# A change to a kernel

A Trainium2 kernel in Tile for eight cores. Each change is traced through the code before it is run; then its result is given, and at the end why.

## The inputs

From the reference program:

~~~python
D_MODEL = 1024
BATCH = 1
SEQ = 256
DEPTH = 1
CHUNK = 64
ROPE_THETA = 10000.0
NORM_EPS = 1e-6
MLA_HEADS = 8
MLA_Q_LORA = 384
MLA_KV_LORA = 256
MLA_NOPE = 128
MLA_ROPE = 64
MLA_V = 128
MLA_QK = MLA_NOPE + MLA_ROPE
MLA_Q_BLOCK = 128
DSA_HEADS = 8
DSA_HEAD_DIM = 128
IDX_HEADS = 8
IDX_HEAD_DIM = 64
IDX_ROPE = 32
DSA_TOPK_MAX = 256
DSA_Q_BLOCK = 16
N_BRANCHES = 2
IN_SPLIT_SIZES = (
    MLA_Q_LORA,
    MLA_KV_LORA,
    MLA_ROPE,
    3 * DSA_HEADS * DSA_HEAD_DIM,
    IDX_HEADS * IDX_HEAD_DIM,
    IDX_HEAD_DIM,
    IDX_HEADS,
    N_BRANCHES * D_MODEL,
)
D_IN = (MLA_Q_LORA + MLA_KV_LORA + MLA_ROPE + 3 * DSA_HEADS * DSA_HEAD_DIM
        + IDX_HEADS * IDX_HEAD_DIM + IDX_HEAD_DIM + IDX_HEADS + N_BRANCHES * D_MODEL)
N_EXPERTS = 32
MOE_TOP_K = 4
D_EXPERT = 1024
SWIGLU_LIMIT = 7.0
SWIGLU_ALPHA = 1.702
MOE_BLOCK = 128
kernel_name = "hybrid_mla_dsa_gated_moe_block"
_drawn_inputs = setup_float32
def setup_float32(seed: int = 0) -> dict:
    key = jax.random.key(0)
    ks = jax.random.split(key, 20)
    def w(k, shape, fan_in):
        return jax.random.normal(k, shape, jnp.float32) * (fan_in ** -0.5)
    def gain(k, shape):
        return 1.0 + 0.05 * jax.random.normal(k, shape, jnp.float32)
    def bias(k, shape, scale=0.01):
        return scale * jax.random.normal(k, shape, jnp.float32)
    L = DEPTH
    return {
        "x": jax.random.normal(ks[0], (BATCH, SEQ, D_MODEL), jnp.float32),
        "norm_attn_g": gain(ks[1], (L, D_MODEL)),
        "w_in": w(ks[2], (L, D_MODEL, D_IN), D_MODEL),
        "q_lora_g": gain(ks[3], (L, MLA_Q_LORA)),
        "kv_lora_g": gain(ks[4], (L, MLA_KV_LORA)),
        "w_uq": w(ks[5], (L, MLA_Q_LORA, MLA_HEADS * MLA_QK), MLA_Q_LORA),
        "w_uk": w(ks[6], (L, MLA_KV_LORA, MLA_HEADS * MLA_NOPE), MLA_KV_LORA),
        "w_uv": w(ks[7], (L, MLA_KV_LORA, MLA_HEADS * MLA_V), MLA_KV_LORA),
        "w_o_mla": w(ks[8], (L, MLA_HEADS * MLA_V, D_MODEL), MLA_HEADS * MLA_V),
        "w_o_dsa": w(ks[9], (L, DSA_HEADS * DSA_HEAD_DIM, D_MODEL), DSA_HEADS * DSA_HEAD_DIM),
        "b_gate": bias(ks[10], (L, N_BRANCHES * D_MODEL), 0.1),
        "w_out": w(ks[11], (L, D_MODEL, D_MODEL), D_MODEL),
        "norm_ffn_g": gain(ks[12], (L, D_MODEL)),
        "w_router": w(ks[13], (L, D_MODEL, N_EXPERTS), D_MODEL),
        "b_router": bias(ks[14], (L, N_EXPERTS)),
        "w_gate_up": w(ks[15], (L, N_EXPERTS, D_MODEL, 2 * D_EXPERT), D_MODEL),
        "b_gate_up": bias(ks[16], (L, N_EXPERTS, 2 * D_EXPERT)),
        "w_down": w(ks[17], (L, N_EXPERTS, D_EXPERT, D_MODEL), D_EXPERT),
        "b_down": bias(ks[18], (L, N_EXPERTS, D_MODEL)),
        "norm_final_g": gain(ks[19], (D_MODEL,)),
    }
def setup_float32(seed=0):
    import zlib
    import numpy as np
    out = dict(_drawn_inputs(seed))
    spreads = {}
    factors = {'q_lora_g': 2.893, 'b_gate_up': 8.0, 'b_down': 8.0}
    for name, (base, spread) in spreads.items():
        noise = np.random.default_rng([zlib.crc32(name.encode()), seed]).standard_normal(out[name].shape)
        drawn = base * np.exp(spread * noise) if base else spread * noise
        out[name] = __import__('jax').numpy.asarray(drawn.astype(out[name].dtype))
    for name, factor in factors.items():
        out[name] = (out[name] * factor).astype(out[name].dtype)
    return out
def setup_inputs():
    return {k: jnp.asarray(v).astype(jnp.bfloat16) for k, v in setup_float32(0).items()}
~~~

## The kernel

This version passes the check below. Parts that the changes do not touch are left out, as marked.

~~~python
import numpy as np
import ml_dtypes
import concourse.bass as bass
import concourse.tile as tile
from concourse import mybir
BF = mybir.dt.bfloat16
F32 = mybir.dt.float32
F16 = mybir.dt.float16
AF = mybir.ActivationFunctionType
OP = mybir.AluOpType
AX = mybir.AxisListType
G8 = [list(range(8))]
C8 = ("core_a", "core_b", "hbm")
EPS = 1e-6
NEG_MASK = -1e30
REPL = -3e38
OFF = -1e9
CAP = 64
NPS = 5
DEPTH = 4
MAGIC = float(0x5F3759DF - (1 << 22))
NSLOT = 28
# ... lines 23 to 36 left out
def _tables():
    def cs(rot, rows):
        half = rot // 2
        inv = (10000.0 ** (-np.arange(half, dtype=np.float32) / half)).astype(np.float32)
        ang = np.arange(256, dtype=np.float32)[None, :] * inv[:, None]
        c = np.ones((rows, 256), np.float32)
        s = np.zeros((rows, 256), np.float32)
        c[:half] = np.cos(ang)
        c[half:rot] = np.cos(ang)
        s[:half] = np.sin(ang)
        s[half:rot] = np.sin(ang)
        return c, s
    def perm(rot, rows):
        half = rot // 2
        m = np.zeros((rows, rows), np.float32)
        for i in range(half):
            m[i + half, i] = -1.0
            m[i, i + half] = 1.0
        return m
    ident = np.eye(128, dtype=np.float32)
# ... lines 57 to 66 left out
    iota = np.tile(np.concatenate([np.arange(64), np.arange(64)])[None].astype(np.float32), (128, 1))
# ... lines 68 to 78 left out
def kernel(tc, ins, outs):
    nc = tc.nc
    pe, act, dve, pool_e, sp = nc.tensor, nc.scalar, nc.vector, nc.gpsimd, nc.sync
    SYNC = mybir.DependencyInfo(mybir.DependencyClass.Sync, mybir.DependencyReason.DATA)
# ... lines 83 to 92 left out
    with contextlib.ExitStack() as st:
        cp = st.enter_context(tc.sbuf_pool(name="keep", bufs=1))
        def T(shape, dt, name):
            return cp.tile(shape, dt, name=name)
# ... lines 97 to 100 left out
        PW = 196
# ... lines 102 to 108 left out
        bufs = [ex1, ex2, ex3, ob_all, xg_all]
        cc = st.enter_context(tc.collective(replica_groups=G8, shared_outs=[b[:] for b in bufs], sems=12))
        sem_i = [0]
        def bcast(dst, src, **kw):
            s = cc.sems[sem_i[0]]
            sem_i[0] += 1
            inc = cc.remote_dma_broadcast_einops(dst, src, remote_sem=s, **kw)
            cc.wait_inc(s, inc, acquire=[dst])
        epst = T([128, 1], F32, "epst")
        dve.memset(epst[:], EPS)
        lnw = T([128, 1], F32, "lnw")
        act.activation(lnw[:], epst[:], AF.Tanh)
        def newton(eng, tl, y, half, tmp):
            I32 = mybir.dt.int32
            if eng is pool_e:
# ... lines 124 to 129 left out
                return
            eng.tensor_scalar(y.bitcast(I32), half.bitcast(I32), -0.5, MAGIC, op0=OP.mult, op1=OP.add)
            for _ in range(2):
                eng.tensor_tensor(tmp, y, y, op=OP.mult)
                eng.tensor_tensor(tmp, tmp, half, op=OP.mult)
                eng.scalar_tensor_tensor(y, tmp, -1.5, y, op0=OP.add, op1=OP.mult)
        wpool = st.enter_context(tc.sbuf_pool(name="wstream", bufs=NSLOT))
        b1_cm = tc.sbuf_pool(name="b1", bufs=1)
        b1 = b1_cm.__enter__()
        a_cm = tc.sbuf_pool(name="pa_", bufs=1)
        ap0 = a_cm.__enter__()
        def B(shape, dt, name):
            return b1.tile(shape, dt, name=name)
        def A(shape, dt, name):
            return ap0.tile(shape, dt, name=name)
        def wcols(c0, n):
            return w_in[:, c0:c0 + n].rearrange("(k p) n -> p k n", p=128)
        def wdyn(base, n):
            return w_in[:, bass.ds(pid * n + base, n)].rearrange("(k p) n -> p k n", p=128)
        stream = []
        WP = []
        def throttle(d):
            if len(stream) >= DEPTH:
                tc.add_manual_dep(d.ins, stream[-DEPTH].ins.name, SYNC, reason="throttle")
            stream.append(d)
        xt = [A([128, 1024], BF, f"x{t}") for t in range(2)]
        ident_t = T([128, 128], BF, "ident")
        ident = ident_t[:]
        ga8 = B([8, 128], BF, "ga8")
        wI = A([128, 8, 136], BF, "wI")
# ... lines 160 to 167 left out
        act.dma_start(out=xt[1][:], in_=x_d[128:256, :])
        sp.dma_start(out=ident, in_=id_d[:, :])
        act.dma_start(out=ga8[:], in_=ins["norm_attn_g"][0].rearrange("(k p) -> k p", p=128))
        sp.dma_start(out=wI[:, :, 0:64], in_=wdyn(3776, 64))
# ... lines 172 to 183 left out
        NCL = 128 + 128 + 64 + 256 * 4
# ... lines 185 to 187 left out
        def cut(n):
            o[0] += n
            return cl[:, o[0] - n:o[0]]
# ... lines 191 to 220 left out
        def load_piece(i):
            e, j = divmod(i, 12)
            w = wpool.tile([128, 2048], BF, tag="w", name=f"w{i}")
            if j < 8:
                c0 = (j % 2) * 1024 + (j // 2) * 256
                src = ins["w_gate_up"][0, e][:, c0:c0 + 256].rearrange("(k p) n -> p k n", p=128)
                dst = w[:].rearrange("p (k n) -> p k n", k=8)
            elif e == 3:
                c0 = (j - 8) * 256
                src = ins["w_down"][0, e][:, c0:c0 + 256].rearrange("(k p) n -> p k n", p=128)
                dst = w[:].rearrange("p (k n) -> p k n", k=8)
            else:
                r0 = (j - 8) * 256
                src = ins["w_down"][0, e][r0:r0 + 256, :].rearrange("(k p) n -> p k n", p=128)
                dst = w[:].rearrange("p (k n) -> p k n", k=2)
            m = dst.shape[1] // 2
            for i in range(2):
                throttle(sp.dma_start(out=dst[:, i * m:(i + 1) * m], in_=src[:, i * m:(i + 1) * m]))
            WP.append(dst)
        for i in range(NSLOT):
            load_piece(i)
# ... lines 242 to 270 left out
        with tc.psum_pool(name="ps", bufs=NPS) as pp, tc.psum_pool(name="pst", bufs=2) as pt, tc.psum_pool(name="pw", bufs=1) as pw:
            E = mybir.EngineType
            ms_cm = tc.manual_schedule(engines={E.PE, E.Activation, E.DVE, E.Pool})
            ms_cm.__enter__()
            ap = b1
            wk = tc.sbuf_pool(name="wk", bufs=2)
            wk_cm, wk = wk, wk.__enter__()
            def PS(name, dt=F32, n=512):
                return pp.tile([128, n], dt, tag="mm", name=name)
            warm_ps = pw.tile([128, 512], F32, name="warm")
            def warm(n):
                for _ in range(n):
                    pe.matmul(warm_ps[:], identh, cl[:, 320:832], start=True, stop=True)
            def PT(name):
                return pt.tile([128, 1024], BF, tag="tp", name=name)
            hT = ap0.tile([128, 8, 256], BF, name="hT")
            hL = ap0.tile([128, 8, 256], BF, name="hL")
            xf = [xt[t][:].bitcast(F32) for t in range(2)]
            tI, m1f, m2f = xf[0][:, 0:256], xf[0][:, 256:512], xf[1][:, 0:256]
            rb = ap.tile([128, 256], F32, name="rb")[:]
            hLf = hL[:].rearrange("p a b -> p (a b)").bitcast(F32)
            ss = ap.tile([128, 2], F32, name="ss")
            rs = ap.tile([128, 2], F32, name="rs")
            hms = ap.tile([128, 2], F32, name="hms")
            ntm = ap.tile([128, 2], F32, name="ntm")
            identk = ap.tile([128, 128], F32, name="identk")
            tps = [(PT if i < 2 else (lambda n: PS(n, BF, 1024)))(f"tp{i}") for i in range(4)]
            def xT(k):
                return tps[k // 2][:, k % 2 * 256:(k % 2 + 1) * 256]
            act.activation(hL[:, 4:8, :].rearrange("p a b -> p (a b)"), xt[0][:], AF.Square, accum_out=ss[:, 0:1])
            tg = PS("tg", BF, 1024)
            pe.transpose(tg[:, 0:8], ga8[:], ident[0:8, 0:8])
            dve.tensor_copy(gat[:], tg[:, 0:8])
            dve.scalar_tensor_tensor(hL[:, 0:4, :].rearrange("p a b -> p (a b)"), xt[1][:], 1.0, xt[1][:], op0=OP.mult, op1=OP.mult, accum_out=ss[:, 1:2])
            for k in (0, 2, 4, 6, 1, 3, 5, 7):
                for t in range(2):
                    pe.transpose(xT(k)[:, t * 128:(t + 1) * 128], xt[t][:, k * 128:(k + 1) * 128], ident)
            psI = PS("psI")
            order = [0, 2, 4, 6, 1, 3, 5, 7]
            pool_e.tensor_scalar(hms[:], ss[:], 0.5 / 1024, 0.5 * EPS, op0=OP.mult, op1=OP.add)
            newton(pool_e, ap, rs[:], hms[:], ntm[:])
            for i, k in enumerate(order):
                sl = xT(k)
                act.activation(hT[:, k, :], sl, AF.Copy, scale=gat[:, k:k + 1])
                dve.scalar_tensor_tensor(hL[:, k, :], sl, gat[:, k:k + 1], hT[:, k, :], op0=OP.mult, op1=OP.subtract)
                pe.matmul(psI[:, 0:256], wI[:, k, 0:128], hT[:, k, :], start=(i == 0), stop=False)
                if i:
                    j = order[i - 1]
                    pe.matmul(psI[:, 0:256], wI[:, j, 0:128], hL[:, j, :], start=False, stop=False)
                if i == 5:
                    psrs = PS("psrs")
                    for t in range(2):
                        pe.matmul(psrs[:, t * 128:(t + 1) * 128], rs[:, t:t + 1].to_broadcast([128, 128]), identf, start=True, stop=True)
            pe.matmul(psI[:, 0:256], wI[:, 7, 0:128], hL[:, 7, :], start=False, stop=True)
            act.copy(tI, psI[:, 0:256])
            act.copy(rb, psrs[:, 0:256])
            psW = PS("psW")
            def headw(t):
                for k in range(8):
                    pe.matmul(psW[:, t * 8:t * 8 + 8], hT[:, k, t * 128:(t + 1) * 128], wI[:, k, 128:136], start=(k == 0), stop=False)
                    pe.matmul(psW[:, t * 8:t * 8 + 8], hL[:, k, t * 128:(t + 1) * 128], wI[:, k, 128:136], start=False, stop=(k == 7))
            headw(1)
            dve.tensor_tensor(m1f, tI, cosI, op=OP.mult)
            rpI = PS("rpI")
            pe.matmul(rpI[:, 0:256], permI, tI, start=True, stop=True)
            headw(0)
            dve.tensor_tensor(m2f, rpI[:, 0:256], sinI, op=OP.mult)
            dve.tensor_tensor(m1f, m1f, m2f, op=OP.add)
            qi = ap.tile([128, 256], BF, name="qi")
            act.copy(qi[0:64, :], m1f[0:64, :])
            dve.tensor_tensor(m2f[64:128, :], m1f[64:128, :], rb[64:128, :], op=OP.mult)
            dve.tensor_tensor(qi[64:128, :], m1f[0:64, :], qi[0:64, :], op=OP.subtract)
            bcast(qi_all[:], qi[:], repeat="R p f -> S p R f")
            widx = ap.tile([128, 2, 8], F32, name="widx")
            dve.tensor_copy(widx[:], psW[:, 0:16].rearrange("p (t r) -> p t r", t=2))
            hN = hT[:].bitcast(F16)
            def norm_h(ks):
                for k in ks:
                    dve.scalar_tensor_tensor(hN[:, k, :], xT(k), gat[:, k:k + 1], rb, op0=OP.mult, op1=OP.mult)
            kih = ap.tile([128, 256], BF, name="kih")
            kil = ap.tile([128, 256], BF, name="kil")
            act.copy(kih[64:128, :], m2f[64:128, :])
            act.copy(kih[0:64, :], m2f[64:128, :])
            norm_h(order[0:2])
            dve.tensor_tensor(kil[64:128, :], m2f[64:128, :], kih[64:128, :], op=OP.subtract)
            act.copy(kil[0:64, :], kil[64:128, :])
            norm_h(order[2:8])
            def proj(ps, w, m, part=slice(0, 8)):
                for i, k in list(enumerate(order))[part]:
                    pe.matmul(ps[0:m, 0:256], w(k), hN[:, k, :], start=(i == 0), stop=(i == 7))
            def across(src, idf, name):
                ps = PS(name)
                for t in range(2):
                    pe.matmul(ps[:, t * 128:(t + 1) * 128], src[:, t:t + 1].to_broadcast([128, 128]), idf, start=True, stop=True)
                return ps
            pool_e.tensor_copy(identk[:], identf)
            pool_e.tensor_copy(sumsel[96:98, 0:1], identh[96:98, 96:97])
            pool_e.tensor_copy(sumsel[96:98, 1:2], identh[96:98, 97:98])
            work = [ap.tile([128, 128], F32, name="work0"), ap.tile([128, 256], F32, name="work1")]
            rls = [cf[:, 256:768], xf[0], hLf[:, 0:512], hLf[:, 512:1024]]
            def raw(t, r0, n, rl):
                nk = 128 * (t + 1)
                ps = PS("psi")
                for i in range(n):
                    dst = ps[:, i * nk:(i + 1) * nk]
                    pe.matmul(dst, qi_all[:, r0 + i, t * 128:(t + 1) * 128], kih[:, 0:nk], start=True, stop=False)
                    pe.matmul(dst, qi_all[:, r0 + i, t * 128:(t + 1) * 128], kil[:, 0:nk], start=False, stop=True)
                act.activation(rl, ps[:], AF.Relu)
                return [rl[:, i * nk:(i + 1) * nk] for i in range(n)]
            def accum(g, r1, r0):
                for i in range(4):
                    r = 4 * g + i
                    for t, rl in ((1, r1), (0, r0)):
                        nk = 128 * (t + 1)
                        prev = maskc[:, 256 - nk:256] if r == 0 else work[t][:]
                        dve.scalar_tensor_tensor(work[t][:], rl[i], widx[:, t, r:r + 1], prev, op0=OP.mult, op1=OP.add)
            pool_e.tensor_copy(lgf[:], lg[:])
            psL = PS("psL")
            lsb = ap.tile([98, 256], F16, name="lsb")
            sqL = ap.tile([96, 256], BF, name="sqL")
# ... lines 391 to 396 left out
            psS = PS("psS")
            pe.matmul(psS[0:98, 0:256], blk[:], sqL[:], start=True, stop=True)
            act.copy(lsb[96:98, :], psS[96:98, 0:256])
            bcast(l_all, lsb[:], repeat="R p f -> S p R f")
            r1 += raw(1, 2, 2, rls[1])
# ... lines 402 to 404 left out
            v_d = ap.tile([128, 2, 128], F16, name="v_d")
            qT = ap.tile([128, 256], F16, name="qT")
            kT = ap.tile([128, 256], F16, name="kT")
            krT = ap.tile([64, 256], F16, name="krT")
            def rope(ps, sc, n, perm, cos, sin, dst):
                tt = wk.tile([128, 256], F16, tag="tt", name="tt")
                m1 = wk.tile([128, 256], F16, tag="m1", name="m1")
                m2 = wk.tile([128, 256], F16, tag="m2", name="m2")
                act.activation(tt[0:n, :], ps[0:n, 0:256], AF.Copy, scale=sc)
                pool_e.tensor_tensor(m1[0:n, :], tt[0:n, :], cos, op=OP.mult)
                def fin():
                    rp = PS("rp")
                    pe.matmul(rp[0:n, 0:256], perm, tt[0:n, :], start=True, stop=True)
                    act.copy(m2[0:n, :], rp[0:n, 0:256])
                    pool_e.tensor_tensor(m2[0:n, :], m2[0:n, :], sin, op=OP.mult)
                    pool_e.tensor_tensor(dst, m1[0:n, :], m2[0:n, :], op=OP.add)
                return fin
            psR = PS("psR")
# ... lines 423 to 434 left out
            for t in range(2):
                ps = PS("psV")
                for k in range(8):
                    pe.matmul(ps[:, 0:128], hN[:, k, t * 128:(t + 1) * 128], wV[:, k, :], start=(k == 0), stop=(k == 7))
                act.copy(v_d[:, t, :], ps[:, 0:128])
            f2()
            gts = [ap.tile([128, 256], F32, name=f"gt{j}") for j in range(2)]
            for j in range(2):
                psG = PS("psG")
                proj(psG, lambda k: wG[:, k, j, :], 128)
                act.copy(gts[j][:], psG[:, 0:256])
            wk_cm.__exit__(None, None, None)
            a_cm.__exit__(None, None, None)
            wk_cm = tc.sbuf_pool(name="wk2", bufs=2, reuse_waits="tile")
            wk = wk_cm.__enter__()
            b2_cm = tc.sbuf_pool(name="b2", bufs=1, reuse_waits="tile")
            ap = b2_cm.__enter__()
            m8 = [ap.tile([128, 8, 8], F32, name=f"m8_{t}") for t in range(2)]
            selb = [ap.tile([128, 128 * (t + 1)], BF, name=f"selb{t}") for t in range(2)]
            fill = []
            def rounds(rr):
                for i in rr:
                    for t in (1, 0):
                        dve.max(m8[t][:, i, :], work[t][:])
                        if fill:
                            fill.pop(0)()
                    for t in (1, 0):
                        dve.match_replace(work[t][:], m8[t][:, i, :], work[t][:], REPL)
                        if fill:
                            fill.pop(0)()
            rtok = ap.tile([128, 2, 2], F32, name="rtok")
            hmr = ap.tile([128, 2, 2], F32, name="hmr")
            ntr = ap.tile([128, 2, 2], F32, name="ntr")
            qnT = ap.tile([128, 256], F16, name="qnT")
            knT = ap.tile([128, 256], F16, name="knT")
            qrT = ap.tile([64, 256], F16, name="qrT")
            tqr = ap.tile([64, 256], F16, name="tqr")
            rps = ap.tile([64, 256], F16, name="rps")
            v_m = ap.tile([128, 2, 128], F16, name="v_m")
            rqs = ap.tile([128, 2], F32, name="rqs")
            rkb = ap.tile([128, 256], F32, name="rkb")
            qm1 = ap.tile([64, 256], F16, name="qm1")
            qm2 = ap.tile([64, 256], F16, name="qm2")
# ... lines 478 to 483 left out
            for r in range(8):
                pe.matmul(psqr[0:64, 0:256], wuq[:, r, 128:192], l_all[0:48, r, :], start=(r == 0), stop=(r == 7))
            act.copy(tqr[:], psqr[0:64, 0:256])
            pskn = PS("pskn")
            for r in range(8):
                pe.matmul(pskn[:, 0:256], wukv[64:96, r, 0, :], l_all[64:96, r, :], start=(r == 0), stop=(r == 7))
            rp = PS("qr")
            pe.matmul(rp[0:64, 0:256], permM[0:64, :], tqr[:], start=True, stop=True)
            psqn = PS("psqn")
            for r in range(8):
                pe.matmul(psqn[:, 0:256], wuq[:, r, 0:128], l_all[0:48, r, :], start=(r == 0), stop=(r == 7))
            pool_e.tensor_tensor(qm1[:], tqr[:], cosM[0:64, :], op=OP.mult)
            act.copy(rps[:], rp[0:64, 0:256])
            pool_e.tensor_tensor(qm2[:], rps[:], sinM[0:64, :], op=OP.mult)
            pool_e.tensor_tensor(qrT[:], qm1[:], qm2[:], op=OP.add)
            act.copy(qnT[:], psqn[:, 0:256])
            rounds(range(0, 3))
            y, hf, tm = rtok[:], hmr[:], ntr[:]
            I32 = mybir.dt.int32
            def scale_sum(j, n):
                return lambda: dve.tensor_scalar(hmr[:, j, :], pv[:, j, :], 0.5 / n, 0.5 * EPS, op0=OP.mult, op1=OP.add)
            fill += [scale_sum(0, 384), scale_sum(1, 256),
                     lambda: dve.tensor_scalar(y.bitcast(I32), hf.bitcast(I32), -0.5, MAGIC, op0=OP.mult, op1=OP.add)]
            for _ in range(2):
                fill += [lambda: dve.tensor_tensor(tm, y, y, op=OP.mult),
                         lambda: dve.tensor_tensor(tm, tm, hf, op=OP.mult),
                         lambda: dve.scalar_tensor_tensor(y, tm, -1.5, y, op0=OP.add, op1=OP.mult)]
            rounds(range(3, 5))
            while fill:
                fill.pop(0)()
            dve.tensor_scalar(rqs[:], rtok[:, 0, :], 192.0 ** -0.5, None, op0=OP.mult)
            psrb = across(rtok[:, 1, :], identk[:], "psrb")
            act.copy(rkb[:], psrb[:, 0:256])
            for t in range(2):
                ps = PS("psvm")
# ... lines 519 to 524 left out
            class Attend:
                def __init__(self, scores, v, name, scale=None):
                    self.scores, self.v, self.name, self.scale = scores, v, name, scale
                    self.oT = ap.tile([128, 256], F16, name=f"oT{name}")
                    self.st = [None, None]
                def top(self, t):
# ... lines 531 to 534 left out
                    nm = ap.tile([128, 1], F32, name="nm" + nme)
                    dve.tensor_reduce(nm[:], ps[:, 0:nk], axis=AX.X, op=OP.max, negate=True)
                    sc = 1.0
                    if self.scale is not None:
                        sc = self.scale[:, t:t + 1]
                        dve.tensor_tensor(nm[:], nm[:], sc, op=OP.mult)
                    p = ap.tile([128, 256], F16, name="p" + nme)
                    rsum = ap.tile([128, 1], F32, name="rsum" + nme)
                    act.activation(p[:, 0:nk], ps[:, 0:nk], AF.Exp, bias=nm[:], scale=sc, accum_out=rsum[:])
                    self.st[t] = (p, rsum)
                def norm(self, t):
                    nk = 128 * (t + 1)
                    nme = f"{self.name}{t}"
                    p, rsum = self.st[t]
                    ri = ap.tile([128, 1], F32, name="ri" + nme)
                    dve.reciprocal(ri[:], rsum[:])
                    dve.tensor_scalar(p[:, 0:nk], p[:, 0:nk], ri[:], None, op0=OP.mult)
                def out(self, t):
                    nk = 128 * (t + 1)
                    p, _ = self.st[t]
                    tp = PT("tpp")[:].bitcast(F16)
                    for kt in range(t + 1):
                        pe.transpose(tp[:, kt * 128:(kt + 1) * 128], p[:, kt * 128:(kt + 1) * 128], identh)
                    pT = ap.tile([128, 256], F16, name=f"pT{self.name}{t}")
                    act.copy(pT[:, 0:nk], tp[:, 0:nk])
                    po = PS("po")
                    for kt in range(t + 1):
                        pe.matmul(po[:, 0:128], self.v[:, kt, :], pT[:, kt * 128:(kt + 1) * 128], start=(kt == 0), stop=(kt == t))
                    act.copy(self.oT[:, t * 128:(t + 1) * 128], po[:, 0:128])
            def s_mla(t, ps, nk):
                pe.matmul(ps, qnT[:, t * 128:(t + 1) * 128], knT[:, 0:nk], start=True, stop=False)
                pe.matmul(ps, qrT[:, t * 128:(t + 1) * 128], krT[:, 0:nk], start=False, stop=False)
                pe.matmul(ps, ident, maskc[:, 256 - nk:256], start=False, stop=True)
            def s_dsa(t, ps, nk):
                pe.matmul(ps, qT[:, t * 128:(t + 1) * 128], kT[:, 0:nk], start=True, stop=False)
                pe.matmul(ps, ident, selb[t][:], start=False, stop=True)
            ma = Attend(s_mla, v_m, "a", scale=rqs)
            da = Attend(s_dsa, v_d, "b")
# ... lines 573 to 586 left out
            tg2 = PT("tg2")
            pe.transpose(tg2[:, 0:128], stg[:], ident)
            da.norm(0)
            da.out(0)
            bcast(ob_all[:], da.oT[:], repeat="R (a j) f -> S (R a) j f", sizes={"j": 8})
            act.activation(bgf[:], tg2[:, 72:74], AF.Copy, scale=0.5)
            act.copy(gownf[:], tg2[:, 74:75])
            for j in range(2):
                act.activation(gts[j][:], gts[j][:], AF.Tanh, scale=0.5, bias=bgf[:, j:j + 1])
            pool_e.tensor_scalar(wrf[:], wr[:], gownf[:], None, op0=OP.mult)
            xcT = ap.tile([128, 256], F32, name="xcT")
            tpx = PT("tpx")
            for t in range(2):
                pe.transpose(tpx[:, t * 128:(t + 1) * 128], xc[:, t, :], ident)
            act.copy(xcT[:], tpx[:, 0:256])
            act.copy(gfn[:], tg2[:, 0:8])
            tv = tg2[:, 8:72].rearrange("p (e j) -> p e j", e=4)
            act.copy(bguf[:, :, 0:8], tv[:, :, 0:8])
            act.activation(bguf[:, :, 8:16], tv[:, :, 8:16], AF.Copy, bias=1.0)
            warm(4)
            us = [ap.tile([128, 256], F32, name=f"u{j}") for j in range(2)]
            for j, (w, src) in enumerate(((woa, oa_all), (wob, ob_all))):
                ps = PS("psy")
                for r in range(8):
                    pe.matmul(ps[:, 0:256], w[:, r, :], src[:, r, :], start=(r == 0), stop=(r == 7))
                warm(10 if j == 0 else 16)
                dve.scalar_tensor_tensor(us[j][:], gts[j][:], 1.0, ps[:, 0:256], op0=OP.add, op1=OP.mult)
            mgT = ap.tile([128, 256], F16, name="mgT")
            dve.tensor_tensor(mgT[:], us[0][:], us[1][:], op=OP.add)
            bcast(mg_all, mgT[:], repeat="R (a j) f -> S (R a) j f", sizes={"j": 8})
            pay = ap.tile([128, 2, PW], BF, name="pay")
            hi, lo = pay[:, :, 128:161], pay[:, :, 162:195]
            stat = ap.tile([128, 2], F32, name="stat")
# ... lines 620 to 624 left out
            x2T = ap.tile([128, 256], F32, name="x2T")
            dve.scalar_tensor_tensor(x2T[:], psT[:, 0:256], 0.5, xcT[:], op0=OP.mult, op1=OP.add)
            psl = PS("psl")
            for t in range(2):
                ps = PS("psx2")
                for r in range(8):
                    pe.matmul(ps[:, 0:128], mg_all[:, r, t * 128:(t + 1) * 128], wou[:, r, :], start=(r == 0), stop=(r == 7))
                dve.scalar_tensor_tensor(pay[:, t, 0:128], ps[:, 0:128], 0.5, xc[:, t, :], op0=OP.mult, op1=OP.add)
                jk = wk.tile([128, 256], BF, tag="tt", name="jk")
                act.activation(jk[:, 0:128], pay[:, t, 0:128], AF.Square, accum_out=stat[:, t:t + 1])
            for t in range(2):
                pe.matmul(psl[:, t * 32:(t + 1) * 32], x2T[:, t * 128:(t + 1) * 128], wrf[:], start=True, stop=True)
            warm(16)
            plv = psl[:, 0:64].rearrange("p (t e) -> p t e", t=2)
            act.copy(hi[:, :, 0:32], plv)
            dve.tensor_copy(hi[:, :, 32], stat[:])
            dve.tensor_tensor(lo[:, :, 32], stat[:], hi[:, :, 32], op=OP.subtract)
            dve.tensor_tensor(lo[:, :, 0:32], plv, hi[:, :, 0:32], op=OP.subtract)
            bcast(xg_all[:], pay[:], repeat="R p t f -> S p R t f")
            pool_e.tensor_copy(blk4[:].rearrange("p (q m) -> p q m", q=4), selc4.unsqueeze(1).to_broadcast([128, 4, 32]))
            for e in range(4):
                pool_e.tensor_scalar(onesrow[:, e, :], ident[:, e:e + 1].to_broadcast([128, CAP]), 2.0, None, op0=OP.mult)
            ewide = ap.tile([128, 384], BF, name="ewide")
            pool_e.memset(ewide[:], 0.0)
            pool_e.tensor_copy(ewide[:, 128:256], ident)
            for t in range(2):
                pool_e.tensor_copy(selres[:, t, :], ewide[:, bass.ds(pid * 32 + 128 * (1 - t), 32)])
            psr = PS("psr")
            for t in range(2):
                for r in range(8):
                    pe.matmul(psr[:, t * 68:(t + 1) * 68], ident, xg_all[:, r, t, 128:196], start=(r == 0), stop=(r == 7))
            warm(12)
            prv = psr[:, 0:136].rearrange("p (t h e) -> p t h e", t=2, h=2)
            red = ap.tile([128, 2, 34], F32, name="red")
            act.copy(red[:], prv[:, :, 0, :])
            dve.tensor_tensor(red[:], red[:], prv[:, :, 1, :], op=OP.add)
            rst = ap.tile([128, 2], F32, name="rst")
            hm2 = ap.tile([128, 2], F32, name="hm2")
            nt2 = ap.tile([128, 2], F32, name="nt2")
            dve.tensor_scalar(hm2[:], red[:, :, 32], 0.5 / 1024, 0.5 * EPS, op0=OP.mult, op1=OP.add)
            newton(dve, ap, rst[:], hm2[:], nt2[:])
            lgt = ap.tile([128, 2, 32], F32, name="lgt")
            wrk = ap.tile([128, 2, 32], F32, name="wrk")
            mx8 = ap.tile([128, 2, 8], F32, name="mx8")
            ex = ap.tile([128, 2, 32], F32, name="ex")
            msk = ap.tile([128, 2, 32], BF, name="msk")
            gte = ap.tile([128, 2, 32], F32, name="gte")
            nmx = ap.tile([128, 2], F32, name="nmx")
            gs = ap.tile([128, 2], F32, name="gs")
            for t in range(2):
                dve.scalar_tensor_tensor(lgt[:, t, :], red[:, t, 0:32], rst[:, t:t + 1], brb, op0=OP.mult, op1=OP.add)
            for t in range(2):
                dve.max(mx8[:, t, :], lgt[:, t, :])
# ... lines 678 to 681 left out
            g4 = cp.tile([128, 2, 4], F32, name="g4")
            m4 = ap.tile([128, 2, 4], BF, name="m4")
            r4 = cp.tile([128, 2, 4], F32, name="r4")
            dve.tensor_copy(m4[:], msk[:, :, bass.ds(pid * 4, 4)])
            psp = PS("psp")
            pe.matmul(psp[:, 0:4], tri, m4[:, 0, :], start=True, stop=True)
            pe.matmul(psp[:, 4:8], ones[:], m4[:, 0, :], start=True, stop=False)
            pe.matmul(psp[:, 4:8], tri, m4[:, 1, :], start=False, stop=True)
            warm(5)
            for t in range(2):
                dve.tensor_scalar(r4[:, t, :], m4[:, t, :], rst[:, t:t + 1], None, op0=OP.mult)
            pos = cp.tile([128, 2, 4], F32, name="pos")
            cnt = cp.tile([128, 4], F32, name="cnt")
            dve.tensor_copy(pos[:], psp[:, 0:8].rearrange("p (t e) -> p t e", t=2))
            for t in range(2):
                pe.matmul(psp[:, 8:12], ones[:], m4[:, t, :], start=(t == 0), stop=(t == 1))
            act.copy(cnt[:], psp[:, 8:12])
            gm = ap.tile([128, 2, 4, CAP], BF, name="gm")
            am = cp.tile([128, 2, 4, 128], BF, name="am")
            for e in range(4):
                for t in range(2):
                    (dve if e < 3 else pool_e).tensor_scalar(gm[:, t, e, :], iota[:, 0:CAP], pos[:, t, e:e + 1], r4[:, t, e:e + 1], op0=OP.is_equal, op1=OP.mult)
            xe = cp.tile([128, 8, 4 * CAP], BF, name="xe")
            for k in range(8):
# ... lines 706 to 708 left out
                if k % 2 == 0:
                    dve.tensor_scalar(xe[:, k, :], ps[:, 0:256], gfn[:, k:k + 1], None, op0=OP.mult)
                else:
                    act.activation(xe[:, k, :], ps[:, 0:256], AF.Copy, scale=gfn[:, k:k + 1])
            I32 = mybir.dt.int32
            npass = cp.tile([128, 8], F32, name="npass")
            nps_i = cp.tile([128, 8], I32, name="nps_i")
            tmp4 = cp.tile([128, 4], F32, name="tmp4")
            pool_e.tensor_scalar(npass[:, 0:4], cnt[:], CAP + 0.5, None, op0=OP.is_gt)
            for i in (2, 3):
                pool_e.tensor_scalar(tmp4[:], cnt[:], i * CAP + 0.5, None, op0=OP.is_gt)
                pool_e.tensor_tensor(npass[:, 0:4], npass[:, 0:4], tmp4[:], op=OP.add)
            pool_e.tensor_tensor(tmp4[:, 0:2], npass[:, 0:2], npass[:, 2:4], op=OP.add)
            pool_e.tensor_tensor(npass[:, 4:5], tmp4[:, 0:1], tmp4[:, 1:2], op=OP.add)
            pool_e.tensor_copy(nps_i[:, 0:5], npass[:, 0:5])
            dve.tensor_scalar(nmx[:], mx8[:, :, 0], -1.0, None, op0=OP.mult)
# ... lines 725 to 727 left out
            gr = ap.tile([128, 2], F32, name="gr")
# ... lines 729 to 731 left out
            cm = cp.tile([128, 4, 256], BF, name="cm")
            for e in range(4):
                for t in range(2):
                    (dve if t == 0 else pool_e).tensor_scalar(am[:, t, e, :], iota, pos[:, t, e:e + 1], g4[:, t, e:e + 1], op0=OP.is_equal, op1=OP.mult)
            ms_cm.__exit__(None, None, None)
            b2_cm.__exit__(None, None, None)
            wk_cm.__exit__(None, None, None)
        b1_cm.__exit__(None, None, None)
        payo_cm = tc.sbuf_pool(name="payo", bufs=1, reuse_waits="tile")
        cp_payo = st.enter_context(payo_cm)
        def glu(hp, e, j, actT, mw):
            gg = mw.tile([128, 4, CAP], BF, tag="gg", name="gg")
            ll = mw.tile([128, 4, CAP], BF, tag="ll", name="ll")
            th = mw.tile([128, 4, CAP], BF, tag="th", name="th")
            dve.tensor_tensor(gg[:], hp[:, 0:4, :], bguf[:, e, j * 4:j * 4 + 4].unsqueeze(2).to_broadcast([128, 4, CAP]), op=OP.add)
            dve.tensor_scalar(gg[:], gg[:], 7.0, None, op0=OP.min)
            dve.tensor_tensor(ll[:], hp[:, 4:8, :], bguf[:, e, 8 + j * 4:12 + j * 4].unsqueeze(2).to_broadcast([128, 4, CAP]), op=OP.add)
            dve.tensor_scalar(ll[:], ll[:], 8.0, -6.0, op0=OP.min, op1=OP.max)
            act.activation(th[:], gg[:], AF.Tanh, scale=0.851)
            if e == 3 and j == 1:
                act.activation(lnw[:], th[:, 0, 0:1], AF.Square)
                act.activation(lnw[:], lnw[:], AF.Sqrt)
            dve.scalar_tensor_tensor(th[:], th[:], 1.0, gg[:], op0=OP.add, op1=OP.mult)
            dve.tensor_tensor(actT[:, j * 4:j * 4 + 4, :], th[:], ll[:], op=OP.mult)
        def permute_cm(dst, src, ne):
            for t in range(2):
                act.copy(dst[:, :, t * 128:(t + 1) * 128].rearrange("p e (s a) -> p e s a", a=16),
                         src.rearrange("p (e s t a) -> p e s t a", e=ne, t=2, a=16)[:, :, :, t, :])
        def overflow(e, tl, psum_h, psum_y, acc, pre, W2):
            dve.tensor_scalar(pos[:, :, e], pos[:, :, e], -float(CAP), None, op0=OP.add)
            for i in range(12):
                if i < 8:
                    c0 = (i % 2) * 1024 + (i // 2) * 256
                    src = ins["w_gate_up"][0, e][:, c0:c0 + 256].rearrange("(k p) n -> p k n", p=128)
                    dst = W2[i][:].rearrange("p (k n) -> p k n", k=8)
                else:
                    src = ins["w_down"][0, e][(i - 8) * 256:(i - 7) * 256, :].rearrange("(k p) n -> p k n", p=128)
                    dst = W2[i][:].rearrange("p (k n) -> p k n", k=2)
                act.dma_start(out=dst, in_=src)
            gmo, amo, xo, cmo, acto, yso = tl
            hp = psum_h
# ... lines 773 to 780 left out
            for t in range(2):
                pe.transpose(tp[:, t * 128:(t + 1) * 128], amo[:, t, :], ident)
            permute_cm(cmo, tp[:, 0:256], 1)
            for j in range(2):
# ... lines 785 to 789 left out
                glu(hp[j], e, j, acto, mwp[0])
            yp = psum_y
            for h in range(2):
                pe.matmul(yp[h * 64:(h + 1) * 64, :], onesrow[:, e, :], bdn[:, h * 512:(h + 1) * 512], start=True, stop=False)
            for i in range(8):
                w = W2[8 + i // 2][:].rearrange("p (k n) -> p k n", k=2)
                for h in range(2):
                    pe.matmul(yp[h * 64:(h + 1) * 64, :], acto[:, i, :], w[:, i % 2, h * 512:(h + 1) * 512], start=False, stop=(i == 7))
            act.copy(yso[:], yp[:])
            for t in range(2):
                for h in range(2):
                    hs_ = slice(h * 512, (h + 1) * 512)
                    pe.matmul(acc[t][h][:], cmo[h * 64:(h + 1) * 64, 0, t * 128:(t + 1) * 128], yso[h * 64:(h + 1) * 64, :], start=True, stop=True)
                    dve.tensor_tensor(pre[:, t, hs_], acc[t][h][:], pre[:, t, hs_], op=OP.add)
        mwp = [None]
        with tc.psum_pool(name="ph", bufs=3) as ph, tc.psum_pool(name="py", bufs=1) as py, \
                tc.psum_pool(name="pa", bufs=1) as pa, tc.sbuf_pool(name="mw", bufs=2, reuse_waits="tile") as mw:
            payo = cp_payo.tile([128, 2, 1024], BF, name="payo")
            acc = [[pa.tile([128, 512], F32, name=f"acc{t}{h}") for h in range(2)] for t in range(2)]
            def more(e, n):
                while len(WP) < min(48, NSLOT + e * 12 + n):
                    load_piece(len(WP))
            hps, acts = {}, {}
            GU = (0, 1, 4, 5, 2, 3, 6, 7)
            def gate_up(e, j, lo, hi):
                if lo == 0:
                    hps[e, j] = ph.tile([128, 8, CAP], F32, tag="hp", name="hp")
                hp = hps[e, j]
                for i in GU[lo:hi]:
                    pc = WP[e * 12 + 4 * j + 2 * (i % 4 // 2) + i // 4]
                    c0 = (i % 2) * 128
                    for k in range(8):
                        pe.matmul(hp[:, i, :], pc[:, k, c0:c0 + 128], xe[:, k, e * CAP:(e + 1) * CAP], start=(k == 0), stop=(k == 7))
                if hi == 8:
                    more(e, 4 * j + 4)
                    if j == 0:
                        acts[e] = mw.tile([128, 8, CAP], BF, tag="actT", name="actT")
                    glu(hp, e, j, acts[e], mw)
            ms2 = tc.manual_schedule(engines={E.PE, E.SP})
            ms2.__enter__()
            gate_up(0, 0, 0, 8)
            total = nc.values_load(nps_i[0:1, 4:5], min_val=0, max_val=12)
            for e in range(3):
                gate_up(e, 1, 0, 8)
                yp = py.tile([128, 512], F32, tag="yp", name="yp")
                def down(lo, hi):
                    for i in range(lo, hi):
                        for h in range(2):
                            pe.matmul(yp[h * 64:(h + 1) * 64, :], acts[e][:, i, :], WP[e * 12 + 8 + i // 2][:, i % 2, h * 512:(h + 1) * 512], start=False, stop=(i == 7))
                for h in range(2):
                    pe.matmul(yp[h * 64:(h + 1) * 64, :], onesrow[:, e, :], bdn[:, h * 512:(h + 1) * 512], start=True, stop=False)
                down(0, 4)
                gate_up(e + 1, 0, 0, 4)
                down(4, 8)
                more(e, 8 + 4)
                ys = mw.tile([128, 512], BF, tag="ys", name="ys")
                act.copy(ys[:], yp[:])
                gate_up(e + 1, 0, 4, 6)
                if e == 0:
                    tpc = ph.tile([128, 512], F32, tag="hp", name="tpc")
                    tpv = tpc[:].bitcast(BF)
                    for ee in range(4):
                        for t in range(2):
                            pe.transpose(tpv[:, ee * 256 + t * 128:ee * 256 + (t + 1) * 128], am[:, t, ee, :], ident)
                    permute_cm(cm[:], tpv, 4)
                    gate_up(1, 0, 6, 8)
                for t in range(2):
                    for h in range(2):
                        pe.matmul(acc[t][h][:], cm[h * 64:(h + 1) * 64, e, t * 128:(t + 1) * 128], ys[h * 64:(h + 1) * 64, :], start=(e == 0), stop=(e == 2))
                if e == 2:
                    pre = mw.tile([128, 2, 1024], F32, tag="pre", name="pre", bufs=1)
                    for t in range(2):
                        dve.tensor_copy(pre[:, t, 0:512], acc[t][0][:])
                        act.copy(pre[:, t, 512:1024], acc[t][1][:])
                    mwp[0] = mw
                    ovt = [mw.tile(sh, BF, tag=nm, name=nm, bufs=1) for nm, sh in (
                        ("gmo", [128, 2, CAP]), ("amo", [128, 2, 128]), ("xo", [128, 8, CAP]),
                        ("cmo", [128, 1, 256]), ("acto", [128, 8, CAP]), ("yso", [128, 512]))]
                    oh = [ph.tile([128, 8, CAP], F32, tag="hp", name=f"oh{i}") for i in range(2)]
                    oy = py.tile([128, 512], F32, tag="yp", name="oy")
                    W2 = [wpool.tile([128, 2048], BF, tag="w", name=f"wo{i}") for i in range(12)]
                    with tc.If(total > 0, preferred_fallthrough_block=True):
                        for ee in range(4):
                            n_e = nc.values_load(nps_i[0:1, ee:ee + 1], min_val=0, max_val=3)
                            with tc.For_i(0, n_e, 1):
                                overflow(ee, ovt, oh, oy, acc, pre, W2)
                if e > 0:
                    gate_up(e + 1, 0, 6, 8)
            gate_up(3, 1, 0, 8)
            actT = acts[3]
            ms2.__exit__(None, None, None)
            a2v = a2a.rearrange("p (t n) -> p t n", t=2)
            for c in range(4):
                cs = slice(c * 256, (c + 1) * 256)
                yp = ph.tile([128, 512], F32, tag="hp", name="yq")
                for h in range(2):
                    n0 = c * 256 + h * 128
                    pe.matmul(yp[h * 64:(h + 1) * 64, 0:128], onesrow[:, 3, :], bdn[:, n0:n0 + 128], start=True, stop=False)
                for i in range(8):
                    for h in range(2):
                        pe.matmul(yp[h * 64:(h + 1) * 64, 0:128], actT[:, i, :], WP[44 + c][:, i, h * 128:(h + 1) * 128], start=False, stop=(i == 7))
                ys = mw.tile([128, 512], BF, tag="ys", name="ys")
                act.copy(ys[:, 0:128], yp[:, 0:128])
                for t in range(2):
                    for h in range(2):
                        pe.matmul(acc[c % 2][h][:, t * 128:(t + 1) * 128], cm[h * 64:(h + 1) * 64, 3, t * 128:(t + 1) * 128], ys[h * 64:(h + 1) * 64, 0:128], start=True, stop=True)
                for h in range(2):
                    hs_ = slice(c * 256 + h * 128, c * 256 + h * 128 + 128)
                    dve.tensor_tensor(payo[:, :, hs_], acc[c % 2][h][:, 0:256].rearrange("p (t n) -> p t n", t=2), pre[:, :, hs_], op=OP.add)
                bcast(a2v[:, :, cs], payo[:, :, cs], rearrange="R (S a) t f -> S (R a) t f")
        with tc.psum_pool(name="pf", bufs=1) as pf, tc.sbuf_pool(name="fw", bufs=1) as fw:
            fp = pf.tile([128, 256], F32, name="fp")
            for t in range(2):
                for q in range(4):
                    pe.matmul(fp[q * 32:(q + 1) * 32, :], selres[:, t, :], xg_all[:, 2 * q:2 * q + 2, t, 0:128], start=(t == 0), stop=False)
            for q in range(4):
                for t in range(2):
                    pe.matmul(fp[q * 32:(q + 1) * 32, :], selc[:, t * 32:(t + 1) * 32], a2v[:, t, q * 256:(q + 1) * 256], start=False, stop=(t == 1))
            fss = fw.tile([128, 1], F32, name="fss")
            fj = fw.tile([128, 256], BF, name="fj")
            act.activation(fj[:], fp[:], AF.Square, accum_out=fss[:])
            fs = pf.tile([128, 1], F32, name="fs")
            pe.matmul(fs[:], blk4[:], fss[:], start=True, stop=True)
            fr = fw.tile([128, 1], F32, name="fr")
            act.activation(fr[:], fs[:], AF.Sqrt, scale=1.0 / 1024, bias=epst[:])
            dve.reciprocal(fr[:], fr[:])
            fo = fw.tile([128, 256], BF, name="fo")
            dve.scalar_tensor_tensor(fo[:], fp[:], fr[:], gfin[:], op0=OP.mult, op1=OP.mult)
            ov = out[0].rearrange("(r a) (q n) -> q a r n", r=8, q=4)
            for g in range(2):
                bcast(fin_all[g * 64:(g + 1) * 64], fo[g * 64:(g + 1) * 64, :], repeat="R p f -> S p R f")
                for q in (2 * g, 2 * g + 1):
                    (sp if q % 2 == 0 else act).dma_start(out=ov[q], in_=fin_all[q * 32:(q + 1) * 32, :, :])
~~~

## The check

Each version is built for the chip and then run in the instruction-level simulator with its race detector on. The run must end, and the outputs must be finite and agree with the reference within bounds. A version can fail by a data race, a semaphore race, a deadlock, NaN or inf, wrong values, a read of memory that it has not written, or a refusal by the build. The simulator fills memory that was never written with NaN and refuses most reads of bytes that still belong to an earlier tile. Tile gives a tile its slot at its first write; tiles of one tag take their slots in the order in which the code first writes them, while other ready work may be reordered; a deadlock over slots is found when the kernel is built. The race detector takes semaphore waits and drains, with what follows from them, as order. Queue order serves between TensorE's matmuls and transposes, except in the row-tile case below; on another engine it does not order a compute instruction's write after an earlier compute instruction's read, whatever the distance. It also counts as data races, when nothing orders them, two engines on one PSUM bank and 32-partition quadrant, reads included; two matmuls from different row tiles of one tiling mode into one bank and quadrant; and two Pool instructions in which different Q7 cores both read or both write the same 16 partitions, the cores being counted from each operand's start partition. A wait on an engine's compute instruction covers its earlier compute instructions. Most reads of SBUF or PSUM bytes last written under another tensor's name are refused, padding included.

## Change 1, to the kernel above

~~~diff
--- before.py
+++ after.py
@@ -876,6 +876,12 @@
                 if e > 0:
                     gate_up(e + 1, 0, 6, 8)
             gate_up(3, 1, 0, 8)
+            pre2 = mw.tile([128, 2, 2, 256], BF, tag="pre2", name="pre2", bufs=1)
+            pool_e.tensor_copy(pre2[:, 0], pre[:, :, 768:1024])
+            pool_e.tensor_tensor(pre2[:, 1], pre[:, :, 768:1024], pre2[:, 0], op=OP.subtract)
+            for h in range(2):
+                for i in range(2):
+                    pe.matmul(acc[1][h][:, 0:256].rearrange("p (t n) -> p t n", t=2), ident, pre2[:, i, :, h * 128:(h + 1) * 128], start=(i == 0), stop=False)
             actT = acts[3]
             ms2.__exit__(None, None, None)
             a2v = a2a.rearrange("p (t n) -> p t n", t=2)
@@ -888,14 +894,22 @@
                 for i in range(8):
                     for h in range(2):
                         pe.matmul(yp[h * 64:(h + 1) * 64, 0:128], actT[:, i, :], WP[44 + c][:, i, h * 128:(h + 1) * 128], start=False, stop=(i == 7))
+                if c == 1:
+                    y1 = py.tile([128, 512], F32, tag="yp", name="y1")
+                    dst = [y1[:, 0:256], y1[:, 256:512]]
+                else:
+                    dst = [acc[c // 3][h][:, 0:256] for h in range(2)]
                 ys = mw.tile([128, 512], BF, tag="ys", name="ys")
                 act.copy(ys[:, 0:128], yp[:, 0:128])
                 for t in range(2):
                     for h in range(2):
-                        pe.matmul(acc[c % 2][h][:, t * 128:(t + 1) * 128], cm[h * 64:(h + 1) * 64, 3, t * 128:(t + 1) * 128], ys[h * 64:(h + 1) * 64, 0:128], start=True, stop=True)
+                        pe.matmul(dst[h][:, t * 128:(t + 1) * 128], cm[h * 64:(h + 1) * 64, 3, t * 128:(t + 1) * 128], ys[h * 64:(h + 1) * 64, 0:128], start=(c < 3), stop=(c < 3 or t == 1))
                 for h in range(2):
                     hs_ = slice(c * 256 + h * 128, c * 256 + h * 128 + 128)
-                    dve.tensor_tensor(payo[:, :, hs_], acc[c % 2][h][:, 0:256].rearrange("p (t n) -> p t n", t=2), pre[:, :, hs_], op=OP.add)
+                    if c == 3:
+                        (dve.tensor_copy if h == 0 else act.copy)(payo[:, :, hs_], dst[h].rearrange("p (t n) -> p t n", t=2))
+                        continue
+                    dve.tensor_tensor(payo[:, :, hs_], dst[h].rearrange("p (t n) -> p t n", t=2), pre[:, :, hs_], op=OP.add)
                 bcast(a2v[:, :, cs], payo[:, :, cs], rearrange="R (S a) t f -> S (R a) t f")
         with tc.psum_pool(name="pf", bufs=1) as pf, tc.sbuf_pool(name="fw", bufs=1) as fw:
             fp = pf.tile([128, 256], F32, name="fp")
~~~

### Trace

1. The hunks, in order.
 - Hunk 1, after `gate_up(3, 1, 0, 8)` and before `ms2.__exit__`: new SBUF tile `pre2` [128,2,2,256] bf16, 2048 bytes per partition, own tag, one buffer. Two Pool instructions read `pre[:, :, 768:1024]` and write `pre2`. Four TensorE matmuls with `ident` write `acc[1][0]` and `acc[1][1]`, columns 0:256.
 - Hunk 2a: at c == 1 a PSUM tile `y1` [128,512] F32, pool `py`, tag "yp". `dst` is two halves of `y1` at c == 1, `acc[0][h]` at c = 0 and 2 (0//3 = 2//3 = 0), and `acc[1][h]` at c = 3.
 - Hunk 2b: the combine matmuls write `dst[h]` with `start=(c < 3)` and `stop=(c < 3 or t == 1)`.
 - Hunk 2c: at c == 3 the add of `pre` becomes a copy, on VectorE for h = 0 and ScalarE for h = 1, followed by `continue`.

2. `pre2`: who writes what it reads? `pre` is written at e == 2 by `dve.tensor_copy(pre[:, t, 0:512], ...)` and `act.copy(pre[:, t, 512:1024], ...)`, and perhaps again in `overflow`. Columns 768:1024 are therefore written under that name before the Pool reads. `pre2[:, 0]` is [128,2,256], as is the source slice. The second Pool instruction reads `pre2[:, 0]` on the same partitions 0:128 as the first wrote it, so each Q7 core reads its own share, and the dependency is tracked as well. All operands are SBUF, so the Trainium skill's ban on Pool access to PSUM is not touched. The slice `pre2[:, 1]` is written in full before the i = 1 matmul reads it.

3. The seeding matmuls. For h = 0: out `acc[1][0][:, 0:256]` viewed [128,2,128], moving operand `pre2[:, i, :, 0:128]`, also [128,2,128]. For h = 1 the moving slice is 128:256. Both operands are bf16, and 256 fp32 columns fit one bank. i = 0 has start=True, i = 1 has start=False, so the bank holds high part plus low part of `pre`. Do earlier readers of `acc[1][h]` stand in the way? Those are the copies into `pre` and, in the overflow block, `dve.tensor_tensor(pre[:, t, hs_], acc[t][h][:], ...)`. They come earlier in the code on the same tiles and are tracked accesses. The suspicion closes there.

4. Does anything disturb the seed before c = 3? In the passing code c = 1 would write `acc[1]`, since c % 2 = 1. Now c = 0 and c = 2 write `acc[0][h]`, and c = 1 writes `y1`. No `start=True` touches either `acc[1]` bank after the seed. At c = 3 the flags are start=False throughout, with stop at t = 1. Each `acc[1][h]` then gets t = 0 into columns 0:128 and t = 1 into 128:256, added on the seed. By value, c = 3 is `pre` columns 768:1024 plus the expert-3 part, split by `h * 128` as in `hs_` (768 + 0 and 768 + 128). The column mapping agrees.

5. Row tiles at c = 3. The seed uses `ident` with 128 contraction rows. The combine uses `cm[h * 64:(h + 1) * 64, ...]`, 64 rows, so its row tile starts at 0 for h = 0 and at 64 for h = 1. Can two row tiles of the 64-row mode meet in one bank? h = 0 goes only to `acc[1][0]`, h = 1 only to `acc[1][1]`, which are separate tiles of 512 F32, each a full 2 KiB bank. The seed belongs to a different tiling mode. No conflict of the listed kind at c = 3.

6. c = 0 and c = 2 by hand. h = 0 writes `acc[0][0]`, h = 1 writes `acc[0][1]`, again one row tile per bank. c = 2 overwrites after VectorE's read for c = 0, a write after a read that is tracked on the tile. Nothing found.

7. c = 1 by hand. `y1 = py.tile([128, 512], F32, ...)` is 512 × 4 = 2048 bytes per partition, exactly one bank. `dst = [y1[:, 0:256], y1[:, 256:512]]` places both halves in that bank. The four matmuls in code order:
 - t = 0, h = 0: stationary `cm[0:64, 3, 0:128]`, moving `ys[0:64, 0:128]`, out `y1[:, 0:128]`, partitions 0 to 127; row tile 0.
 - t = 0, h = 1: stationary `cm[64:128, 3, 0:128]`, moving `ys[64:128, 0:128]`, out `y1[:, 256:384]`, partitions 0 to 127; row tile 64.
 - t = 1, h = 0: out `y1[:, 128:256]`; row tile 0.
 - t = 1, h = 1: out `y1[:, 384:512]`; row tile 64.
 
 Neighbouring matmuls therefore come from different row tiles of the same 64-row mode and write all four quadrants of one bank.

8. Does anything order the first two? All four wait only on inputs: `ys` from `act.copy(ys[:, 0:128], yp[:, 0:128])`, and `cm`. No other engine reads `y1` between them; VectorE's `dve.tensor_tensor(payo[:, :, hs_], dst[h]...)` follows all four. The columns are disjoint, so there is no data dependency. The Trainium skill, on PSUM, states that different row tiles may not access the same bank at the same time, that software must keep them apart, and that two such TensorE writes raise the collision error. Tile leaves a pair of TensorE instructions to queue order, and the check's queue order excludes row tiles. This is a data race on PSUM that nothing closes. The earlier layout avoided it by giving each h its own `acc[...][h]` bank.

9. Are the flags at c = 1 a second fault? Every matmul has start=True and stop=True. Each start clears the bits of the whole bank but not the data, and no later matmul accumulates there. All 512 columns get written. Values would be right if the writes were ordered.

10. The "yp" slot. `py` has one buffer; the earlier holders are the `yp` of e = 0 to 2 and `oy`, whose last use is inside the overflow block. `y1` is first written later in code order, and its release waits on nothing that comes after it. No cycle appears. The `yq` tiles use `ph`, tag "hp", unchanged.

11. The copies at c = 3. VectorE reads `acc[1][0]` and ScalarE reads `acc[1][1]`, different banks, so they do not collide. `continue` belongs to the inner `for h` loop, so `bcast(a2v[:, :, cs], ...)` still runs for c = 3 and the semaphore count of four broadcasts stands. The two writes into `payo` cover 768:896 and 896:1024 before the broadcast reads them.

12. Space: `pre2` adds 2048 bytes per partition in `mw`. The total cannot be formed from the printed lines, so it is left uncounted. The hidden lines of `overflow` do not bear on step 8.

13. Weighing. The seed, the slot, the flags and the final copies hold up. The fault is the shared `y1` bank at c = 1, met on every run, because expert 3's combine is unconditional and no wait lies between h = 0 and h = 1. The race detector is forecast to report two row tiles writing one bank and quadrant.

Verdict before the run: it fails with a data race (chance of passing: 4 in 100).

### Result

The version failed with a data race.

~~~text
concourse.bass_interp.WorkerRaceCondition: Worker process crashed during simulation: 1 (exit code 1), 2 (exit code 1), 3 (exit code 1), 4 (exit code 1), 5 (exit code 1), 6 (exit code 1), 7 (exit code 1), 8 (exit code 1)
Worker 1 raised bass_rust.PsumBankConflict: PSUM bank conflict (core 0): PE WRITE(y1_3003) and the earlier PE WRITE(y1_3003) both use PSUM bank 3, partitions 0-31, and nothing orders them: the earlier instruction is PE instruction #2079 and engine PE is only synchronized with PE instructions through #2053. PSUM collision: two Tensor Engine matmuls from different row tiles (stationary operands at SBUF partitions 0 and 64, tiling mode 64x128) write the same PSUM bank quadrant (partitions 0-127 and 0-127) without ordering. The PE array runs different row tiles of one tiling mode concurrently; on  [cut]
Prior Instruction I-3006 :  PE Matmult wait:S[Activation_88]>=113 out=[dt.float32@y1_3003_set:[[512, 128], [1, 128]]] in=[dt.bfloat16@ys_3004_set:[[512, 64], [1, 128]], dt.bfloat16@cm_1158_set+768:[[1024, 64], [1, 128]]] start_tensor_calc=True stop_tensor_calc=True tile_size=(64, 128) tile_position=(0, 0) ldweights=False  layer=timed_kernel
Current Instruction I-3007 :  PE Matmult out=[dt.float32@y1_3003_set+256:[[512, 128], [1, 128]]] in=[dt.bfloat16@ys_3004_set+32768:[[512, 64], [1, 128]], dt.bfloat16@cm_1158_set+66304:[[1024, 64], [1, 128]]] start_tensor_calc=True stop_tensor_calc=True tile_size=(64, 128) tile_position=(64, 0) ldweights=False  layer=timed_kernel
Prior Instruction Traceback:
File "kernel.py", line 906, in kernel
pe.matmul(dst[h][:, t * 128:(t + 1) * 128], cm[h * 64:(h + 1) * 64, 3, t * 128:(t + 1) * 128], ys[h * 64:(h + 1) * 64, 0:128], start=(c < 3), stop=(c < 3 or t == 1))
~~~

## Trying a fix

Steps 7 and 8 already found this fault. Instructions I-3006 and I-3007 are the t = 0 matmuls of h = 0 and h = 1 at c == 1, at tile positions (0, 0) and (64, 0), both writing `y1` in bank 3. Each h needs its own bank.

~~~diff
--- before.py
+++ after.py
@@ -897,5 +897,6 @@
                 if c == 1:
                     y1 = py.tile([128, 512], F32, tag="yp", name="y1")
-                    dst = [y1[:, 0:256], y1[:, 256:512]]
+                    y2 = ph.tile([128, 512], F32, tag="hp", name="y2")
+                    dst = [y1[:, 0:256], y2[:, 0:256]]
                 else:
                     dst = [acc[c // 3][h][:, 0:256] for h in range(2)]
~~~

Row tile 0 now writes only `y1` and row tile 64 only `y2`, so no bank holds both. PSUM stays at 3 + 1 + 4 = 8 banks. `y2` is one more holder of the three "hp" slots, first written after c = 1's `yq` and before c = 2's, and it waits only on earlier readers, so no slot cycle is seen. The remaining risk is a fault hidden behind the first one, in the seeded accumulation at c = 3. Chance of passing: 88 in 100.

The patched version passed the check.

The run confirms that a bank for each h closes the race and that `y2` in an "hp" slot causes no deadlock; the patched version was not run on a chip. The patch cures the fault and keeps the whole change. Its cost is that `y2` shares the three "hp" slots with the `yq` tiles.

## Why change 1 failed

The rule that decides the case is in the Trainium skill's PSUM page: matmuls from different row tiles may not write one bank and quadrant at the same time, even at disjoint columns, and software must keep them apart. Before the change `acc[c % 2][h]` gave each h its own bank. A chip would be harmed: the skill reports error 1004 for such writes at four or more fp32 columns per matmul, and these write 128.

The trace in hindsight. The forecast was right. Steps 7 and 8 decided it, and the message names the first pair that step 7 listed. Steps 2 and 3 mention `overflow`, whose lines are partly left out, without resting the finding on them. The patched version keeps the seed and the c = 3 copies, so its pass bears on steps 3 to 5 and 11 in the simulator. It also keeps `y1` in the "yp" slot, which raised no deadlock, as step 10 foresaw. Step 9 was not put to a run: in the patched version each h has its own bank, so no start at c = 1 touches the bank of the other h. The space for `pre2`, left uncounted in step 12, was enough for the build.

To carry over. When matmul outputs that had separate PSUM tiles are packed into one bank, compare the start partitions of their stationary operands: 64-row operands at 0 and 64 are different row tiles, and where they are of one tiling mode and their outputs share a quadrant they need a bank each, or a wait or an explicit drain between them, even with disjoint columns. The same holds for the other row tiles of one tiling mode.
